# A change to a kernel

A Trainium2 kernel in raw Bass for eight cores. Each change is traced through the code before it is run; then its result is given, and at the end why.

## The inputs

From the reference program:

~~~python
D_MODEL = 2048
BATCH = 8
SEQ = 2048
DEPTH = 1
DEC_BATCH = 8
DEC_SEQ = 64
PAST_LEN = 1024
CHUNK = 64
Q_BLOCK = 128
FOX_HEADS = 12
FOX_HEAD_DIM = 128
FOX_WIDTH = FOX_HEADS * FOX_HEAD_DIM
CONV_WIDTH = 1536
CONV_K = 3
MEM_TOKENS = 256
MEM_HEADS = 4
MEM_HEAD_DIM = 256
MEM_WIDTH = MEM_HEADS * MEM_HEAD_DIM
N_BRANCH = 3
LN_EPS = 1e-5
NEG_INF = -1e30
DN_ALPHA = (2 * DEPTH) ** 0.25
DN_BETA = (8 * DEPTH) ** -0.25
IN_SIZES = (FOX_WIDTH, FOX_WIDTH, FOX_WIDTH, FOX_HEADS, FOX_WIDTH,
            CONV_WIDTH, CONV_WIDTH, CONV_WIDTH, CONV_WIDTH, MEM_WIDTH, MEM_WIDTH)
IN_WIDTH = 4 * FOX_WIDTH + FOX_HEADS + 4 * CONV_WIDTH + 2 * MEM_WIDTH
kernel_name = "fox_shortconv_memxattn_gated_hybrid_step"
def setup_inputs(seed: int = 0) -> dict:
    key = jax.random.key(seed)
    ks = jax.random.split(key, 24)
    f32 = jnp.float32
    L = DEPTH
    def nrm(k, shape, scale):
        return jax.random.normal(k, shape, f32) * scale
    return {
        "x_prompt": nrm(ks[0], (BATCH, SEQ, D_MODEL), 1.0),
        "x_sample": nrm(ks[1], (DEC_BATCH, DEC_SEQ, D_MODEL), 1.0),
        "mem_prompt": nrm(ks[2], (BATCH, MEM_TOKENS, D_MODEL), 1.0),
        "cache_fox_k": nrm(ks[3], (L, DEC_BATCH, PAST_LEN, FOX_HEADS, FOX_HEAD_DIM), 1.0),
        "cache_fox_v": nrm(ks[4], (L, DEC_BATCH, PAST_LEN, FOX_HEADS, FOX_HEAD_DIM), 1.0),
        "cache_fox_logf": jax.nn.log_sigmoid(nrm(ks[5], (L, DEC_BATCH, PAST_LEN, FOX_HEADS), 1.0) + 3.0),
        "state_conv": nrm(ks[6], (L, DEC_BATCH, CONV_K - 1, CONV_WIDTH), 1.0),
        "cache_mem_k": nrm(ks[7], (L, DEC_BATCH, MEM_TOKENS, MEM_HEADS, MEM_HEAD_DIM), 1.0),
        "cache_mem_v": nrm(ks[8], (L, DEC_BATCH, MEM_TOKENS, MEM_HEADS, MEM_HEAD_DIM), 1.0),
        "w_in": nrm(ks[9], (L, D_MODEL, IN_WIDTH), D_MODEL ** -0.5),
        "fox_bf": jnp.linspace(1.0, 4.0, FOX_HEADS)[None, :] + nrm(ks[10], (L, FOX_HEADS), 0.1),
        "conv_w": nrm(ks[11], (L, CONV_K, CONV_WIDTH), CONV_K ** -0.5),
        "conv_b": nrm(ks[12], (L, CONV_WIDTH), 0.01),
        "w_mem_kv": nrm(ks[13], (L, D_MODEL, 2 * MEM_WIDTH), D_MODEL ** -0.5),
        "w_fox_out": nrm(ks[14], (L, FOX_WIDTH, D_MODEL), FOX_WIDTH ** -0.5 * DN_BETA),
        "w_conv_out": nrm(ks[15], (L, CONV_WIDTH, D_MODEL), CONV_WIDTH ** -0.5 * DN_BETA),
        "w_mem_out": nrm(ks[16], (L, MEM_WIDTH, D_MODEL), MEM_WIDTH ** -0.5 * DN_BETA),
        "w_merge": nrm(ks[17], (L, D_MODEL, N_BRANCH * D_MODEL), D_MODEL ** -0.5),
        "b_merge": nrm(ks[18], (L, N_BRANCH * D_MODEL), 0.01),
        "w_o": nrm(ks[19], (L, D_MODEL, D_MODEL), D_MODEL ** -0.5 * DN_BETA),
        "ln_g": 1.0 + nrm(ks[20], (L, D_MODEL), 0.01),
        "ln_b": nrm(ks[21], (L, D_MODEL), 0.01),
    }
~~~

## The kernel

This version passes the check below. Parts that the changes do not touch are left out, as marked.

~~~python
import collections
import heapq
import numpy as np
import ml_dtypes
import concourse.bass as bass
import concourse.mybir as mybir
from concourse.bass_utils import run_bass_kernel_spmd
F32 = mybir.dt.float32
BF16 = mybir.dt.bfloat16
ALU = mybir.AluOpType
AF = mybir.ActivationFunctionType
PE, ACT, DVE, POOL, SP = "pe", "act", "dve", "pool", "sp"
# ... lines 13 to 27 left out
class Op:
    __slots__ = ("eng", "fn", "deps", "dmasem", "marked", "val")
    def __init__(self, eng, fn):
        self.eng = eng
# ... lines 32 to 36 left out
class Sched:
# ... lines 38 to 47 left out
    def _dep(self, op, prod):
# ... lines 49 to 55 left out
        if prod.eng == op.eng and op.dmasem is None:
            if prod.eng == PE or not self.sync_same:
# ... lines 58 to 60 left out
    def add(self, eng, fn, reads=(), writes=(), dmasem=None):
        op = Op(eng, fn)
        op.dmasem = dmasem
        for r in reads:
            self._dep(op, r.w)
            if r.x:
                for rr in r.r.values():
                    if rr.eng != eng:
# ... lines 69 to 75 left out
        key = dmasem if dmasem is not None else eng
# ... lines 77 to 81 left out
        self.ops[eng].append(op)
        return op
    def emit(self, block, es):
# ... lines 85 to 94 left out
        def run(e, engobj):
            waited = {}
            for op in self.ops[e]:
                need = {}
                for (p, dv) in op.deps:
                    if p.dmasem is not None:
                        key, v = p.dmasem.sem, dv
                    else:
                        key, v = esem[p.eng], p.val
# ... lines 104 to 119 left out
        def _(eng):
            run(PE, eng)
        @block.scalar
        def _(eng):
            run(ACT, eng)
        @block.vector
        def _(eng):
            run(DVE, eng)
        @block.gpsimd
        def _(eng):
            run(POOL, eng)
        @block.sync
        def _(eng):
            run(SP, eng)
# ... lines 134 to 212 left out
SB_LO, SB_HI = 16512, 229376 - 2048
# ... lines 214 to 264 left out
    __slots__ = ("done", "cbs")
    def __init__(self, done=False):
        self.done = done
        self.cbs = []
    def set(self):
        self.done = True
        cbs, self.cbs = self.cbs, []
        for c in cbs:
            c()
def when(flags, fn):
    left = [f for f in flags if not f.done]
    if not left:
        fn()
        return
    n = [len(left)]
    def hit():
        n[0] -= 1
        if n[0] == 0:
            fn()
    for f in left:
        f.cbs.append(hit)
class Em:
    def __init__(self, S):
        self.S = S
        self.t = 0.0
        self.heap = []
        self.n = 0
        self.busy = False
        self.now = 0.0
        self.idle = []
        self.tab = None
        self.lowq = {DVE: collections.deque()}
        self.fr = {e: 0.0 for e in (ACT, DVE, POOL, SP)}
    def cur(self):
        return self.now if self.busy else self.t
    def push(self, tm, fn):
        self.n += 1
        heapq.heappush(self.heap, (tm, self.n, fn))
    def drain(self):
        if self.busy:
            return
        self.busy = True
        while self.heap and self.heap[0][0] <= self.t:
            tm, _, fn = heapq.heappop(self.heap)
            self.now = tm
            fn()
        self.busy = False
    def pe(self, fn, ncols, reads, writes):
        self.S.add(PE, fn, reads=reads, writes=writes)
        c = max(ncols, 60) / 2400.0 + 0.0025
        self.t += c
        self.drain()
        return c
    def pf(self, lat=0.22):
        f = Flag()
        self.later(lat, f.set)
        return f
    def later(self, us, fn):
        self.push(self.cur() + us, fn)
    def op(self, eng, us, fn, reads, writes, then=None, tab=None):
        self.S.add(eng, fn, reads=reads, writes=writes)
        s = max(self.cur(), self.fr[eng])
        if tab is not None and tab != self.tab:
            self.tab = tab
            s += 1.3
        self.fr[eng] = s + us
        if then is not None:
            self.push(s + us + LAT, then)
    def dma(self, eng, fn, reads, writes, sem, us=3.0, then=None, cost=0.4):
        self.S.add(eng, fn, reads=reads, writes=writes, dmasem=sem)
        s = max(self.cur(), self.fr[eng])
        self.fr[eng] = s + (0.55 if eng == POOL else cost)
        if then is not None:
            self.push(s + us, then)
    def low(self, eng, fn, age=AGE):
        q = self.lowq[eng]
        q.append((self.cur(), fn))
        if len(q) == 1:
            self.pump(eng, age)
    def pump(self, eng, age):
# ... lines 345 to 351 stand in the diff
    def settle(self):
        while self.heap:
            self.t = max(self.t, self.heap[0][0])
            self.drain()
    def loop(self, gen, hi=None):
        alive, gate = gen is not None, None
        if hi is not None:
            hi.free = not alive
        while True:
            self.drain()
            if hi is not None and hi.step(False):
                continue
            if alive and (gate is None or gate.done):
                try:
                    gate = next(gen)
                except StopIteration:
                    alive = False
                    if hi is not None:
                        hi.free = True
                continue
            if hi is not None and hi.step(True):
                continue
            if not alive and (hi is None or hi.finished()):
                return
            assert self.heap, "stuck"
            if self.heap[0][0] > self.t + 0.3:
                self.idle.append((self.t, self.heap[0][0] - self.t))
            self.t = max(self.t, self.heap[0][0])
def actd(n):
    return 0.17 + n / 1200.0
def dved(n):
    return 0.157 + n / 960.0
def poold(n):
    return 0.10 + n / 450.0
def chain(*gens):
    for g in gens:
        yield from g
def tt(n0, n):
    return range(n0 // NB2, (n0 + n - 1) // NB2 + 1)
class Pair:
    def __init__(self, kind, arg, srcs):
        self.kind, self.arg, self.srcs = kind, arg, srcs
        self.lf = [[Flag(), Flag()], [Flag(), Flag()]]
        self.s = [Flag() for _ in range(4)]
        self.fin, self.opened = Flag(), Flag()
        self.slot = self.ws = self.wsf = None
        self.split = False
class Slot:
    pass
class Obj:
    pass
class Blk:
    def __init__(self, done=False):
        self.qready = Flag(done)
        self.cqr = Flag(done)
        self.eqe = Flag(done)
        self.started = Flag(done)
        self.sdone = Flag(done)
        self.cqdone = Flag(done)
        self.eqfree = Flag(done)
        self.o6free = Flag(done)
        self.o7free = Flag(done)
        self.accd = Flag(done)
        self.accfree = Flag(done)
        self.rsum = Flag(done)
        self.accm = Flag(done)
        self.nbe = Flag(done)
        self.stored = Flag(done)
        self.lfree = Flag(done)
        self.fin = Flag(done)
        self.sgr = Flag(done)
        self.offpv = Flag(done)
        self.ond = Flag(done)
        self.allpv = Flag(done)
        self.hld = Flag(done)
def build():
    nc = bass.Bass("TRN2", target_bir_lowering=False)
    I = {n: nc.dram_tensor(n, s, dt, kind="ExternalInput").ap() for (n, s, dt) in IN_SPECS}
    O = {n: nc.dram_tensor(n, s, F32, kind="ExternalOutput").ap() for (n, s) in OUT_SPECS}
    cum_scr = nc.dram_tensor("cum_scr", [H, NP + NS], F32).ap()
# ... lines 432 to 456 left out
    S = Sched(nc)
    E = Em(S)
    bank = nc.alloc_psum_tensor("bank", [128, 8, 512], F32)
    bankr = [Res(f"bank{i}", True) for i in range(8)]
    XT0 = SB_LO + 3968
    XS0 = XT0 + 67584
    PS0 = XS0 + 50688
    WS0 = PS0 + 16384
    TT0 = WS0 + 6144
    ES0 = TT0 + 11264
    AT = ES0 + 1408
    C0 = Region(SB, SB_LO, XT0)
# ... lines 469 to 492 left out
    xall = SB.at(XT0, "xT", [128, 6, 16, NB], BF16, [r for rs in r_xT for r in rs])
    xT = [xall[:, b, :, :] for b in range(6)]
    r_xs = [[Res(f"xs{p}_{i}") for i in range(3)] for p in range(3)]
    xs = [SB.at(XS0 + 16896 * p, f"xs{p}", [128, 3, 8, NB], BF16, r_xs[p]) for p in range(3)]
    dq = [0.0]
    def pload(dst, src, reads, writes, sem, mb, then=None):
        S.add(POOL, DMA(dst, src), reads=reads, writes=writes, dmasem=sem)
        s = max(E.cur(), E.fr[POOL])
        E.fr[POOL] = s + 0.55
# ... lines 502 to 524 left out
    for i in range(2):
        t = Slot()
        t.r = [Res(f"T{i}a"), Res(f"T{i}b"), Res(f"T{i}c")]
        t.t = SB.at(TT0 + 5632 * i, f"T{i}", [128, 4, NB], F32, t.r)
# ... lines 529 to 669 left out
    def nj(T, k):
        fr = T.free
        left = [k]
        def hit():
            left[0] -= 1
            if left[0] == 0:
                fr.set()
# ... lines 677 to 1017 left out
        A.on = R.ring("on", 1, [128, 512], F32).items[0]
# ... lines 1019 to 1072 left out
        b.on, b.ron = A.on
# ... lines 1074 to 1470 left out
    def c_ca(c, p):
        def end(T):
            f, fr = T.f, T.free
# ... lines 1474 to 1480 left out
            if p < 2:
                E.op(DVE, 0.9, TT(u[:, 2:706], f[:, 0:704], f[:, 704:1408], ALU.mult), T.r, [ru], fr.set)
            else:
                E.op(POOL, 0.2, COPY(u[:, 642:644], sconvT[:, c, :]), [r_c2], [ru])
                E.op(DVE, 0.85, TT(u[:, 2:642], f[:, 0:640], f[:, 704:1344], ALU.mult), T.r, [ru])
                E.op(DVE, 0.25, TT(u[:, 644:708], f[:, 640:704], f[:, 1344:1408], ALU.mult), T.r, [ru], fr.set)
# ... lines 1487 to 1492 left out
                if k == 0 and p == 2:
                    E.op(POOL, 0.2, COPY(utail[:, c, :], u[:, 640:642]), [ru], [r_ut])
                    E.op(POOL, 0.2, COPY(ustail[:, c, :], u[:, 706:708]), [ru], [r_ut])
            E.later(1.0, lambda: tap(1))
            E.later(2.4, lambda: tap(0))
        return Cons(end)
    def c_cb(c, p):
        def func(k):
            return (AF.Silu, None, []) if k == 0 else (AF.Copy, None, [])
        def mid(T):
            E.op(ACT, 0.45, ACTF(T.t[:, 1, :], T.t[:, 1, :], AF.Silu), [T.r[2]], [T.r[2]], None, AF.Silu)
        def end(T):
            f, fr = T.f, T.free
            y, ry = ylive.pop((c, p))
            if p < 2:
                E.op(DVE, 0.9, TT(f[:, 704:1408], f[:, 704:1408], y[:, 0:704], ALU.mult), T.r + [ry], T.r)
            else:
                E.op(DVE, 0.85, TT(f[:, 704:1344], f[:, 704:1344], y[:, 0:640], ALU.mult), T.r + [ry], T.r)
                E.op(DVE, 0.25, TT(f[:, 1344:1408], f[:, 1344:1408], y[:, 642:706], ALU.mult), T.r + [ry], T.r)
            def po():
                a, ra = a7.next()
                E.op(POOL, 1.7, TT(a[:], f[:, 704:1408], f[:, 0:704], ALU.mult), T.r, [ra],
                     lambda: (fr.set(), late(2.0, a_scr[1][p][:, c, :], a[:], [ra], [r_as[1][p][c]], d_a7[id(ra)])))
            E.later(1.0, po)
        return Cons(end, func, mid)
    def c_wm(g, p):
        u, j = g // 8, g % 8
        def func(k):
            col = 2 * g + k
            return (AF.Sigmoid, bm[:, col:col + 1], [r_c2])
        def mid(T):
            for k in range(2):
                col = 2 * g + k
                E.op(ACT, 0.58, ACTF(T.t[:, 2 * k + 1, :], T.t[:, 2 * k + 1, :], AF.Sigmoid, bias=bm[:, col:col + 1]), [T.r[2], r_c2], [T.r[2]])
        def end(T):
            late(0.8, g_scr[u][j][p], T.t[:], T.r, [r_gs[u][j][p]], T.d[0], T.free.set)
        return Cons(end, func, mid)
    CONS.update({"CA": c_ca, "CB": c_cb, "WM": c_wm})
    mpos = [0]
    def mems(k):
        for _ in range(k):
            if mpos[0] < len(munits):
                b = munits[mpos[0]]
                mpos[0] += 1
                yield from mem_unit(b)
    def one(pr):
        yield from pair_units(pr)
        go()
    def table(fn, then):
        E.op(ACT, 0.2, ACTF(tabt[:, 0:1], ones1[:, 0:1], fn), [r_const], [r_tabt], then, fn)
    def memq(f):
        yield f
        yield from mems(2)
    def silus(c):
        for b in munits[2 * c:2 * c + 2]:
            if b.h >= 2:
                when([b.ld], lambda b=b: E.op(ACT, 0.79, ACTF(b.sg[:], b.sg[:], AF.Silu), [b.rsg], [b.rsg], b.sl.set, AF.Silu))
    for c in range(12):
        f = Flag()
        E.later(2.8 if c else 5.0, lambda: table(AF.Exp, f.set))
        E.loop(one(order3[2 * c]), GenHi(memq(f)))
        E.later(0.7, lambda: table(AF.Silu, None))
        E.later(3.0, lambda c=c: silus(c + 1))
        E.loop(one(order3[2 * c + 1]))
    sdma(O["cvp_o"], utail[:], [r_ut], [], S.dmasem("utail", True))
    sdma(O["cvs_o"], ustail[:], [r_ut], [], S.dmasem("ustail", True))
    AOFF = {}
    for p in range(3):
        AOFF[(0, p)] = XS0 + 16896 * p
        AOFF[(1, p)] = XT0 + 16896 * p
    AOFF[(2, 0)], AOFF[(2, 1)], AOFF[(2, 2)] = AT + 16384, AT + 27648, XT0 + 50688
    a_t = {}
    d_ab = {k: S.dmasem(f"ab{k[0]}_{k[1]}") for k in AOFF}
    def load_a(u, p):
        r = Res(f"a{u}_{p}")
        t = SB.at(AOFF[(u, p)], f"a{u}_{p}", [128, NCH[u], NB2], BF16, [r])
        a_t[(u, p)] = (t, r)
        S.add(SP, DMA(t[:], a_scr[u][p]), reads=r_as[u][p], writes=[r], dmasem=d_ab[(u, p)])
    stream = []
    OUTW = ("w_fox_out", "w_conv_out", "w_mem_out")
# ... lines 1573 to 1579 stand in the diff
        i = len(slots)
        r = Res(f"ring{i}")
        slots.append((SB.at(off, f"ring{i}", [128, 16, 128], BF16, [r]), r, S.dmasem(f"ring{i}")))
        return i
    spos = [0]
    where = {}
    def load_next(si):
        if spos[0] >= len(stream):
            return
        key, src, nk = stream[spos[0]]
        spos[0] += 1
        t, r, d = slots[si]
        where[key] = si
        dst = t[:, 0:nk, :] if nk else t[:].rearrange("p a b -> p (a b)")
        S.add(POOL, DMA(dst, src), writes=[r], dmasem=d)
    def W(key):
        t, r, d = slots[where[key]]
        return t, r
    def Wfree(key, us=2.5):
        si = where.pop(key)
        E.later(us, lambda: load_next(si))
    gb_ = []
    d_g = {}
    def mkg(off):
# ... lines 1604 to 1610 stand in the diff
    gpos = [0]
    gr = Ring(gb_)
    def load_g(k=1):
        for _ in range(k):
            if gpos[0] < len(gseq):
                u, j, p = gseq[gpos[0]]
                t, r = gr.next()
                gl[gpos[0]] = (t, r)
                gpos[0] += 1
                S.add(SP, DMA(t[:], g_scr[u][j // 2][p][:, 2 * (j % 2):2 * (j % 2) + 2, :]), reads=[r_gs[u][j // 2][p]],
                      writes=[r], dmasem=d_g[id(r)])
    def open_g():
        load_a(2, 0)
        for k in range(5):
            mkg(AT + 38912 + 2816 * k)
            load_g()
    def p4f():
        for i, pr in enumerate(order4[:22]):
            yield from pair_units(pr)
            if i == 19:
                lag[0] = 0.5
            if i == 20:
                wsD.t = SB.at(AT + 27648, "wsd", [128, 3, 8, 128], BF16, wsD.r)
                for k in range(4):
                    load_next(mk4(AT + 4096 * k))
                open_g()
            go()
        y, z = order4[22:]
        for p in range(3):
            yield from unit(y, p, c_wm(22, p), p == 2)
            if p == 2:
                pass
            yield from unit(z, p, c_wm(23, p), p == 2)
# ... lines 1644 to 1654 stand in the diff
    rtr = [Res(f"tr{i}") for i in range(3)]
    tr = Ring([(SB.at(o, f"tr{i}", [128, 2, NB], F32, [rtr[i]]), rtr[i]) for i, o in enumerate((TT0, TT0 + 2816, WS0))])
    mbr = Region(SB, WS0 + 2816, TT0).ring("mb", 2, [128, 2 * NB], BF16)
# ... lines 1658 to 1675 stand in the diff
    def mT_load(i):
        n = min(256, NT - 256 * i)
        r = Res(f"mT{i}")
        t0 = 256 * i
        mT[i] = (SB.at(MTOFF[i], f"mT{i}", [128, 16, n], BF16, [r]), r, n)
        S.add(SP, DMA(mT[i][0][:], mb_scr[i]), reads=[r_mb[j][p] for j in range(16) for p in range(t0 // 704, (t0 + n - 1) // 704 + 1)],
              writes=[r], dmasem=d_mTs[i])
    NR = 4
    XOFF = [AT + 27648, XS0 + 33792, XS0 + 41984, XT0 + 58880]
    xq = {}
    x32 = [[None, Res(f"x32{i}")] for i in range(NR)]
    d_x32 = {id(r): S.dmasem(f"x32_{i}") for i, (t, r) in enumerate(x32)}
    d_yo = {id(r): S.dmasem(f"yo_{i}", True) for i, (t, r) in enumerate(x32)}
    def load_x32(tc):
        if tc >= 17:
            return
        t0, tn = TCH[tc]
        e = x32[tc % NR]
        if e[0] is None:
            e[0] = SB.at(XOFF[tc % NR], f"x32{tc}", [128, D], F32, [e[1]])
        t, r = e
        xq[tc] = (t, r)
        src = I["xp"][t0:t0 + tn, :] if tc < 16 else I["xs"]
        S.add(SP, DMA(t[0:tn, :], src), writes=[r], dmasem=d_x32[id(r)])
    for n, (j, p) in enumerate(OU):
        acc_ = None
        for u in range(3):
            b0 = PAIR.next()
            wo, rwo = W(("WO", u, j))
            at, ra = a_t[(u, p)]
            for hf in range(2):
                for k in range(NCH[u]):
                    E.pe(MM(bank[:, b0 + hf, 0:NB], wo[:, k, :], at[:, k, NB * hf:NB * hf + NB], k == 0, k == NCH[u] - 1), NB,
                         [rwo, ra], [bankr[b0 + hf]])
            if p == 2:
                Wfree(("WO", u, j), 0.3)
            load_g()
            g, rg = gl.pop(3 * n + u)
            t, r = tr.next()
            S.add(DVE, TT(t[:], bank[:, b0:b0 + 2, 0:NB], g[:], ALU.mult), reads=[bankr[b0], bankr[b0 + 1], rg], writes=[r])
            if u == 0:
                acc_ = (t, r)
            elif u == 1:
                S.add(DVE, TT(acc_[0][:], acc_[0][:], t[:], ALU.add), reads=[acc_[1], r], writes=[acc_[1]])
            else:
                mb, rmb = mbr.next()
                S.add(DVE, TT(mb[:], acc_[0][:].rearrange("p a b -> p (a b)"), t[:].rearrange("p a b -> p (a b)"), ALU.add), reads=[acc_[1], r], writes=[rmb])
        def out(j=j, p=p, mb=mb, rmb=rmb):
            t0 = 704 * p
            for i in range(t0 // 256, (t0 + 703) // 256 + 1):
                a, b = max(t0, 256 * i), min(t0 + 704, 256 * i + 256)
                S.add(SP, DMA(mb_scr[i][:, j, a - 256 * i:b - 256 * i], mb[:, a - t0:b - t0]), reads=[rmb],
                      writes=[r_mb[j][p]], dmasem=d_mb[id(rmb)])
        E.later(2.0, out)
        if n == len(OU) - 5:
            for k in range(8):
                E.later(4.9 * k, lambda k=k: load_wob(k))
            E.later(6.0, lambda: mT_load(0))
    E.settle()
    r_ln = [Res("lng"), Res("lnb")]
    lng = SB.at(WS0, "lng", [128, D], F32, [r_ln[0]])
    lnb = SB.at(AT + 38912, "lnb", [128, D], F32, [r_ln[1]])
    L0 = Region(SB, WS0 + 8192, TT0 + 5632)
    r_stat = [Res(f"stat{i}") for i in range(3)]
    stats = [L0.tile(f"stats{i}", [128, 4, 6], F32, [r_stat[i]]) for i in range(3)]
    mv_ = [L0.tile(f"mv{i}", [128, 4], F32, [r_stat[i]]) for i in range(3)]
    load_x32(0)
    load_x32(1)
    mT_load(1)
    S.add(SP, DMA(lng[:], I["ln_g"].partition_broadcast(128)), writes=[r_ln[0]], dmasem=S.dmasem("lng"))
    S.add(SP, DMA(lnb[:], I["ln_b"].partition_broadcast(128)), writes=[r_ln[1]], dmasem=S.dmasem("lnb"))
    mT_load(2)
    load_x32(2)
    for i in range(3, 9):
        mT_load(i)
    HB = Ring([(bank[:, i, :], bankr[i]) for i in range(8)])
    def wo_piece(k):
        if k in wob:
            return wob[k][0], wob[k][1]
        t, r = W(("WOB", k))
# ... lines 1756 to 1788 left out
        S.add(DVE, lambda e, o_=m[0:tn, 0:2], i_=stats[s][0:tn, :, :].rearrange("p a b -> p (a b)"): e.bn_aggr(out=o_, in_=i_),
              reads=[r_stat[s]], writes=[r_stat[s]])
        S.add(ACT, ACTF(m[0:tn, 2:3], m[0:tn, 1:2], AF.Sqrt, bias=epsb[0:tn, 0:1]), reads=[r_stat[s], r_const], writes=[r_stat[s]])
        S.add(DVE, lambda e, o_=m[0:tn, 2:3]: e.reciprocal(out=o_, in_=o_), reads=[r_stat[s]], writes=[r_stat[s]])
# ... lines 1793 to 1894 left out
~~~

## The check

Each version is built for the chip and then run in the instruction-level simulator with its race detector on. The run must end, and the outputs must be finite and agree with the reference within bounds. A version can fail by a data race, a semaphore race, a deadlock, NaN or inf, wrong values, a read of memory that it has not written, or a refusal by the build. The simulator fills memory that was never written with NaN and refuses most reads of bytes that still belong to an earlier tile.

## Change 1, to the kernel above

~~~diff
--- before.py
+++ after.py
@@ -345,7 +345,7 @@
         q = self.lowq[eng]
         while q:
             t = self.cur()
-            if self.fr[eng] > t + 0.02 and t - q[0][0] < age:
+            if self.fr[eng] > t + 0.02 and t < q[0][0] + age - 1e-6:
                 self.push(min(self.fr[eng], q[0][0] + age), lambda: self.pump(eng, age))
                 return
             q.popleft()[1]()
@@ -1573,7 +1573,7 @@
     for j in range(16):
         for u in range(3):
             stream.append((("WO", u, j), I[OUTW[u]][j], NCH[u]))
-    for k in range(9, 16):
+    for k in range(8, 16):
         stream.append((("WOB", k), I["w_o"][k], 0))
     slots = []
     def mk4(off):
@@ -1604,7 +1604,7 @@
         r = Res(f"g{len(gb_)}")
         d_g[id(r)] = S.dmasem(f"g{len(gb_)}")
         gb_.append((SB.at(off, f"g{len(gb_)}", [128, 2, NB], F32, [r]), r))
-    OU = [(j, p) for p in range(3) for j in (0, 1)] + [(j, p) for j in range(2, 14) for p in range(3)] \
+    OU = [(j, p) for p in range(3) for j in (0, 1, 2)] + [(j, p) for j in range(3, 14) for p in range(3)] \
         + [(j, p) for p in range(3) for j in (14, 15)]
     gl = {}
     gseq = [(u, j, p) for (j, p) in OU for u in range(3)]
@@ -1644,11 +1644,10 @@
             if p == 0:
                 load_a(0, 0)
                 E.later(8.3, lambda: load_a(1, 0))
-            if p == 1:
-                load_a(0, 1)
     E.loop(p4f())
     for k in range(4):
         load_next(mk4(PS0 + 4096 * k))
+    load_next(mk4(TT0 + 5632))
     for k in range(2):
         mkg(XT0 + 61952 + 2816 * k)
     load_g()
@@ -1658,18 +1657,18 @@
     d_mb = {id(r): S.dmasem(f"mb{i}") for i, (t, r) in enumerate(mbr.items)}
     PAIR = Ring([0, 2, 4, 6])
     def rest_a():
+        load_a(0, 1)
         load_a(1, 1)
         load_a(2, 1)
     E.later(3.0, rest_a)
     for i in range(3):
-        E.later(9.0 + 5.5 * i, lambda i=i: load_a(i, 2))
+        E.later(20.0 + 8.0 * i, lambda i=i: load_a(i, 2))
     wob = {}
-    WOBOFF = [XS0 + 4096 * i for i in range(4)] + [XT0 + 4096 * i for i in range(4)] + [TT0 + 5632]
+    WOBOFF = [XS0 + 4096 * i for i in range(4)] + [XT0 + 4096 * i for i in range(4)]
     def load_wob(k):
         r = Res(f"wob{k}")
         wob[k] = (SB.at(WOBOFF[k], f"wob{k}", [128, D], BF16, [r]), r)
         S.add(POOL, DMA(wob[k][0][:], I["w_o"][k]), writes=[r], dmasem=S.dmasem(f"wob{k}"))
-    E.later(40.0, lambda: load_wob(8))
     mT = {}
     d_mTs = [S.dmasem(f"mT{i}") for i in range(9)]
     MTOFF = [AT + 16384, XS0 + 16896, XS0 + 16896 + 8192, XT0 + 16896, XT0 + 16896 + 8192, XT0 + 50688, XT0 + 33792, XT0 + 41984, AT + 38912 + 8192]
~~~

### Trace

1. The hunks, in order.
   - `pump`: the age test changes from `t - q[0][0] < age` to `t < q[0][0] + age - 1e-6`. It touches emission timing of the low-priority DVE queue only.
   - `stream`: the WOB keys start at 8 instead of 9.
   - `OU`: the p-outer head covers j = 0, 1, 2 instead of j = 0, 1.
   - `p4f`: `load_a(0, 1)` at p == 1 is removed.
   - After `E.loop(p4f())`: `load_next(mk4(TT0 + 5632))` adds a ninth ring slot.
   - `rest_a` gains `load_a(0, 1)`, and the p = 2 loads move from 9.0, 14.5, 20.0 to 20.0, 28.0, 36.0 us.
   - `WOBOFF` loses `TT0 + 5632`, and `load_wob(8)` at 40.0 is removed.

2. `pump`. When the test holds, it pushes `min(self.fr[eng], q[0][0] + age)`. Can the event come back at an equal time and push itself again? Under the new test t is at least 1e-6 below `q[0][0] + age`, and `fr` is above t + 0.02, so the pushed time is strictly later. At or past the age it pops and runs. The old form could round into a repeat; the new one cannot. Operations move by at most a microsecond fraction. This closes.

3. `OU` count. Before: 6 + 36 + 6 = 48. After: 9 + 33 + 6 = 48. `len(OU) - 5` is 43, which is (15, 0) in both. The tail is (14,0), (15,0), (14,1), (15,1), (14,2), (15,2), so `load_wob` 0..7 still starts after the last p = 0 use of `a(0,0)` and `a(1,0)`. `gseq` is built from the same `OU`, and `gl.pop(3 * n + u)` follows it.

4. Ring residency. The first nine entries need WO keys for j = 0, 1, 2 and u = 0..2, nine in all, because `Wfree` runs only at p == 2. Slots: four at AT, four at PS0, one at TT0 + 5632, nine in all. The first nine stream entries are exactly those keys, so `where[key]` exists for (2,0).
   Middle trip: entry 6 is (0,2), which frees three slots 0.3 us later; drains inside `E.pe` reload them with j = 3 well before entry 9, (3,0). In the tail six keys are needed against nine slots.
   Last trip: the stream has 48 + 8 = 56 entries; nine first loads plus 47 of the 48 frees reach WOB 15, and `E.settle()` runs the rest. The 48th free meets `spos[0] >= len(stream)` and returns. This closes.

5. WOB 8. `wo_piece(k)` uses `wob` for 0..7 and `W(("WOB", k))` otherwise. Key ("WOB", 8) is now in the stream, with `nk` 0 giving the whole 4096-byte row. There is no missing key.

6. Activation loads. One entry of `OU` is 2 x (12 + 12 + 8) = 64 matmuls of about 0.149 us, or 9.5 us. Is `a_t[(0,1)]` set before entry 3? Entry 3 begins near 28.6 us of PE time and `rest_a` runs at 3.0. Are the p = 2 tiles set before entry 6, near 57 us? The last is added at 36.0. Both hold. Their addresses are unchanged, and moving `load_a(0,1)` later only adds earlier readers. Dependencies point to operations already added, so queues emitted in that order form no wait cycle from this. No deadlock here.

7. Early gate reads. Entry (2,0) reads `r_gs[u][1][0]`, that is g = 1, 9, 17. The last two printed units are g = 22 and 23. If `order4` follows g, as `c_wm(22, p)` for `order4[22]` suggests, those gates were stored earlier. `load_g` also lists `r_gs` as a read. No fault shows.

8. Space of the new slot. XT0 = 20480, XS0 = 88064, PS0 = 138752, WS0 = 155136, TT0 = 161280, ES0 = 172544. The slot covers 166912 to 171008, below ES0. `tr` 0 and 1 end at 166912; `L0` ends at TT0 + 5632 = 166912; `lng` ends at WS0 + 8192 = 163328. Later tiles printed do not overlap it. But `T{i}` sits at `TT0 + 5632 * i` with 4 x 352 x 4 = 5632 bytes, so the slot lies exactly on T1.

9. Is T1 finished when the ninth load is added? `loop` returns at `if not alive and (hi is None or hi.finished()): return`. That line does not ask for an empty heap. The generator's last printed act is `yield from unit(z, p, c_wm(23, p), p == 2)`. The consumer's work follows as events: `mid` adds two 0.58 us Sigmoids into `T.t`, and `end` adds the store with `late(0.8, g_scr[u][j][p], T.t[:], ...)`. Unless `unit` ends on a gate for its own slot, which is in lines left out, these are still in the heap when the generator stops.

10. The new line runs at that moment without `E.later`: `mk4` calls `SB.at`, then `load_next` does `S.add(POOL, DMA(dst, src), writes=[r], dmasem=d)` with `r` the new `ring8`. It can wait only for T1 operations already added. Operations of the last unit that are added afterwards name `T.r`, not `ring8`. The removed code put the same bytes under `wob8` only through `E.later(40.0, ...)`, when that tail had been emitted. The PS0 slots added beside it do not show the same T hazard.

11. Does the last unit use T0 or T1? There are two slots. The y unit of p = 2 has the other one and is one unit older, so its store is added in time. Slot choice is in left-out lines. Two facts point to T1. Printed stage totals are even (24 pairs x 3 units), so plain alternation from T0 ends on T1. Also `tr` is placed on T0 right after the loop in the passing code; if `SB.at` inherits at creation, as the create-at-load style of `load_x32` and `load_a` suggests, a pending T0 store would have raced there. If the last unit uses T0, the new slot is safe.

12. Consequence if it is T1: the Pool-issued DMA writes 4096 bytes of T1 while ACT and DVE still write the gates there and the SP store reads them. The Trainium skill's DMA page gives the completion semaphore as the ordering an author has; different queues give none. The race detector meets this before any value comparison. Wrong gates or weights would be the later symptom.

13. Weighing: ring counts, stream, activation loads and space close. The riskiest access is the ninth slot's immediate load over T1, with no line that orders it after the last unit's pending evacuation and store. It depends on left-out slot choice and on the end of `unit`, so it is likely rather than certain. The forecast is a data race on T1's bytes, with a pass if the last unit sits in T0 or is gated.

Verdict before the run: it fails with a data race (chance of passing: 43 in 100).

### Result

The version failed with a data race.

~~~text
RaceCondition: Single-core race (core 0)
WRITE(ring8_113_155) without proper synchronization with prior op WRITE(T1_27_69) which is Activation instruction #2457, but this WRITE is only synchronized with Activation instructions through #2455. The current op is SDMA packets on SWDGE queue 0 (qPoolDynamic) engines 0,1,2,3,4,5,6,7,8,9,10,11,12,13,14,15 (#396 on engine 0).
Prior Instruction I-28747 : ACT Activation out=[dt.float32@T1_27_69_set+352:[[1408, 128], [1, 352]]] in=[dt.float32@T1_27_69_set+352:[[1408, 128], [1, 352]], dt.float32@bm_8_50_set+46:[[48, 128], [1, 1]], 1, 0] func=ActivationFunctionType.Sigmoid  update:S[prog_act]++1
Current Instruction I-36442 :  PL DMACopy out=[dt.bfloat16@ring8_113_155_set:[[2048, 128], [1, 1024]]] in=[dt.float32@w_mem_out_set+262144:[[1024, 128], [1, 1024]]] queue=qPoolDynamic mode=Copy oob_is_err=True cce_op=AluOpType.bypass single_packet=False ant_dge_precooked=False  update:S[dma_ring8]+=16
~~~

## Trying a fix

Steps 9 to 12 found it: the write to ring8 by Pool DMA #396 is ordered after Activation #2455, not #2457, the Sigmoid on T1. The immediate `load_next(mk4(TT0 + 5632))` must be emitted after the last unit's evacuation and store.

~~~diff
--- before.py
+++ after.py
@@ -1648,5 +1648,5 @@
     for k in range(4):
         load_next(mk4(PS0 + 4096 * k))
-    load_next(mk4(TT0 + 5632))
+    E.later(12.0, lambda: load_next(mk4(TT0 + 5632)))
     for k in range(2):
         mkg(XT0 + 61952 + 2816 * k)
~~~

At 12.0 the last unit's two Sigmoids and its store have likely been added, so the slot, created in the same event, inherits them. Its key ("WO", 2, 2) is first wanted near 26 us, and no other `load_next` runs before entry 6, so stream order holds. The margins are about 8 us before and 14 us after. The risk is a second fault, in the moved activation loads or late tiles, that this race hid. Chance of passing: 86 in 100.

The patched version passed the check.

The patched version passed the simulator's check (it was not run on a chip), so 12.0 orders the load after T1's tail and nothing else fails. The patch cures the fault and gives up only the ninth load's early start. The 8 us margin is a guess at left-out lines, and so is the way `SB.at` makes the new slot inherit T1's operations. The 12.0 is a fixed delay in the emission model, not a gate on the last unit. "Pool DMA #396" is false: #396 counts SDMA packets on engine 0. "No other `load_next` runs before entry 6" is false: the four PS0 loads do, but they are added before the delayed load, so stream order still holds.

## Why change 1 failed

The rule, from the message and the code: a load gets waits only for operations already added, so new bytes over T1 need the last unit's operations added first. Before the change the 40.0 delay protected them.

A chip could be harmed too: the Trainium skill's overview calls unsynchronised access to the same memory a real hazard, and its DMA page says that DMA engines do not wait on semaphores, so the missing wait for the Sigmoid's `prog_act` count belongs on the issuing Pool queue before the DMA.

The trace in hindsight. The forecast before the run was right. Steps 9 and 10 decided it, and the patched version bears them out.

Step 12 is false at "writes 4096 bytes of T1": the ninth entry has `nk` = 8, so 8 x 128 x 2 = 2048 bytes, as the message's 1024 bf16 elements show. Step 8's "lies exactly on T1" is loose: the 4096-byte slot starts at T1's base and covers 4096 of its 5632 bytes.

Step 11's slot choice and the end of `unit` in step 9 rested on left-out lines; the message settles T1 and the missing gate. The pending SP store and DVE writes in step 12 are guesses that no run shows.

To carry over. When a change places a new buffer on bytes of a previous phase's staging tile, check whether that phase's deferred consumers have already been added at the point where the load is added. The end of the generator loop does not show it while events may remain in the heap.
